# A change to a kernel

A Trainium2 kernel in raw Bass. Each change is traced through the code before it is run; then its result is given, and at the end why.

## The inputs

From the reference program:

~~~python
D_MODEL = 1024
BATCH = 1
SEQ = 256
DEPTH = 2
CTX_LEN = 256
GRID_W = 64
CONV_DIM = 512
CONV_K = 31
NA_HEADS = 8
HEAD_DIM = 64
NA_DIM = NA_HEADS * HEAD_DIM
NA_KH_MAX = 8
NA_KW = 16
ROPE_THETA = 10000.0
FFN_DIM = 2816
FFN_CONV_K = 3
N_BRANCH = 2
EPS = 1e-6
GLU_END = 2 * CONV_DIM
QKV_END = GLU_END + 3 * NA_DIM
IN_DIM = QKV_END + N_BRANCH * D_MODEL
N_META = 16
A_HEAD_DIM = 64
A_W = D_MODEL // 2
A_HEADS = A_W // A_HEAD_DIM
IDX_HEADS = 8
IDX_DIM = 64
TOPK_MAX = 256
B_HEAD_DIM = 64
B_HALF = B_HEAD_DIM // 2
B_W = D_MODEL // 4
B_HEADS = B_W // B_HEAD_DIM
C_HEAD_DIM = 64
C_W = D_MODEL // 4
C_HEADS = C_W // C_HEAD_DIM
RET_CHUNK = 128
ROPE_BASE = 10000.0
REL_BUCKETS = 32
REL_MAX_DIST = 128
D_FF = 4 * D_MODEL
Q_BLOCK = 128
IN_SIZES = (A_W, A_W, A_W, IDX_HEADS * IDX_DIM, IDX_DIM, IDX_HEADS, B_W, B_W, B_W, C_W, C_W, C_W, C_W)
IN_COLS = sum(IN_SIZES)
_first_inputs = second_inputs
_narrow_inputs = second_inputs
_drawn_inputs = setup_inputs
def setup_inputs(seed=0):
    out = dict(first_inputs(seed))
    for name, value in second_inputs(seed + 1).items():
        if name != "x":
            out[name + "_2"] = value
    return out
def setup_inputs(seed=0):
    import zlib
    import numpy as np
    out = dict(_drawn_inputs(seed))
    spreads = {}
    factors = {'na_rpb': 4.416, 'diff_lambda_2': 3.727}
    for name, (base, spread) in spreads.items():
        noise = np.random.default_rng([zlib.crc32(name.encode()), seed]).standard_normal(out[name].shape)
        drawn = base * np.exp(spread * noise) if base else spread * noise
        out[name] = jnp.asarray(drawn.astype(out[name].dtype))
    for name, factor in factors.items():
        out[name] = (out[name] * factor).astype(out[name].dtype)
    return out
~~~

## The kernel

This version passes the check below. Parts that the changes do not touch are left out, as marked.

~~~python
import math
from contextlib import ExitStack
import concourse.bass as bass
import numpy as np
from concourse import mybir
F32 = mybir.dt.float32
F32R = mybir.dt.float32r
ALU = mybir.AluOpType
ACT = mybir.ActivationFunctionType
AXX = mybir.AxisListType.X
P = 128
D = 1024
DC = D // P
SEQ = 256
# ... lines 15 to 19 left out
GRID_W = 64
CONV_C = 512 // P
TAPS = 31
HALO = TAPS // 2
HEADS = 8
HD = 64
QC = HEADS * HD // P
FF_C = 2816 // P
RPB_PAD = 128
T_BOTH = SEQ + CTX
# ... lines 30 to 78 left out
def build(nc, A, out, marks):
# ... lines 80 to 93 left out
    def done(name, key, by=1):
        s = sem(GROUP.get(name, name))
        counts[GROUP.get(name, name)] += by
        assert (name, key) not in seen, (name, key)
        seen[name, key] = counts[GROUP.get(name, name)]
        return s, by
    def again(name, n):
        counts[name] += n
    def after(name, key, plus=0):
        at_ = SAME.get(name, name)
        return sem(GROUP.get(at_, at_)), marks.get((name, key), 1) + plus
    with ctx:
# ... lines 106 to 115 left out
        bank = [ctx.enter_context(nc.psum_tensor(f"bank{i}", [P, 512], F32)) for i in range(8)]
        lin, aux = bank[0:4], bank[4:8]
# ... lines 118 to 135 left out
        nt, nr = nb[:, 0:2, :], nb[:, 2:4, :]
# ... lines 137 to 157 left out
        h_hi = sb("h_hi", [DC, T_BOTH], F32R)
        h_lo = sb("h_lo", [DC, T_BOTH], F32R)
# ... lines 160 to 176 left out
        cv = sb("cv", [CONV_C, T_BOTH])
# ... lines 178 to 183 left out
        cos1, sin1, win = tab1[:, 0:SEQ], tab1[:, SEQ:2 * SEQ], tab1[:, 2 * SEQ:2 * SEQ + GRID_W]
# ... lines 185 to 191 left out
        cos2, sin2, causal = tab2[:, 0:T2], tab2[:, T2:2 * T2], tab2[:, 2 * T2:2 * T2 + N1 + N2]
# ... lines 193 to 213 left out
        KI, QI, QCR, KCR, QB, KB, QA, KA, GC = 0, 1, 5, 7, 9, 11, 13, 17, 21
# ... lines 215 to 224 left out
        by_offset = nc.dram_tensor("rpb_by_offset", (DEPTH, HEADS, 7, GRID_W, RPB_PAD), F32).ap()
        def par(layer, name, c=None, plus=0):
# ... lines 227 to 234 left out
        for kind, size in (("l1", L1_SLABS), ("l2", L2_SLABS)):
# ... lines 236 to 239 left out
        def streams(ap, layer, lo=0, hi=SEQ):
            n = 2 if layer == 0 else 1
            return ap[:, 0:n * SEQ].rearrange("p (s t) -> p s t", s=n)[:, :, lo:hi]
# ... lines 243 to 275 left out
        L2_PLAN += [("slab", c) for c in range(QB, QA)]
        beside = [[("slab", c)] for c in range(QA, GC)] + [[("vals", 0, q)] for q in range(4)]
        beside += [[("slab", GC)], [("slab", GC + 1)], []]
# ... lines 279 to 287 left out
        for st in L2_PLAN:
            if st[0] in ("slab", "vals"):
# ... lines 290 to 294 left out
        def cols2(layer, key=False):
            return slice(META if layer and not key else 0, T2)
        def is_key(c):
            return c in (KI, KCR, KCR + 1, KB, KB + 1) or KA <= c < GC
        def has_values(t):
            return UNITS[t][0::2] != ("b", 0)
        def l2_bank(step):
            at_ = L2_AT[step[0], step[1], 0] if step[0] == "vals" else L2_AT[step]
            return at_ % 4
        def ada_area(u):
            return u if u < ADA_GROUP else u - ADA_GROUP if u < 7 else (u - 7) % 2
        def ada_before(u):
            return None if u < ADA_GROUP else u - ADA_GROUP if u < 7 else u - 3 if u < 9 else u - 2
# ... lines 308 to 313 stand in the diff
            def load(i, it=None):
                plus = 0 if it is None else it * 8
                if i >= RING:
                    sp.wait_ge(sem("w_lo_ready"), i - RING + 1 + plus)
                src = A["wstream"][i] if it is None else A["wstream"][bass.ds(i + plus, 1)].rearrange("a p n -> (a p) n")
                sp.dma_start(raw[:, i % RING, :], src).then_inc(sem(f"slab_landed{i % RING}"), 16)
# ... lines 320 to 326 left out
            def spread_rows(layer, h):
                off = ((layer * HEADS + h) * 15 + 4) * RPB_PAD
                src = bass.AP(A["rpb"].tensor, off, [[RPB_PAD, 7], [0, GRID_W], [1, RPB_PAD]])
                sp.dma_start(by_offset[layer, h], src).then_inc(*done(f"rpb_rows{layer}", h, 16))
# ... lines 331 to 358 left out
            for c in range(DC):
                sp.wait_ge(*after("out_ready", c))
                sp.dma_start(out[c * P:(c + 1) * P, :], nb[:, c % 4, 0:SEQ]).then_inc(*done(f"stored{c % 4}", c, 16))
# ... lines 362 to 382 left out
        def _(act):
# ... lines 384 to 395 left out
            def copy(dst, src, **kw):
                return act.activation(dst, src, ACT.Copy, **kw)
# ... lines 398 to 402 left out
            act.dma_start(tab1[:, :], tb[:, TAB["cos1"][0]:TAB["win"][1]]).then_inc(*done("tab1_in", 0, 16))
# ... lines 404 to 407 left out
            def ada_copy(g):
# ... lines 409 to 411 left out
                copy(ada_part[:, g % 2, :], aux[2 + g % 2][:, :]).then_inc(*done("ada_part_out", g))
            def load_bias(layer, h):
                for t in range(2):
                    for r in range(2):
                        off = ((layer * HEADS + h) * 7 + 3 - (2 * t + r)) * GRID_W * RPB_PAD + GRID_W - 1
                        src = bass.AP(by_offset.tensor, off, [[RPB_PAD - 1, GRID_W], [GRID_W * RPB_PAD, 4], [1, GRID_W]])
# ... lines 418 to 420 left out
            def root(dst, mean, name, key):
                act.activation(dst, mean, ACT.Sqrt, bias=eps[:, 0:1]).then_inc(*done(name, key))
            def norm(tag, X_, T, k_ready, summed=True, slab=None):
                for c in range(DC):
# ... lines 425 to 430 left out
                    dst = rinv[:, 0:T] if not summed and c == 0 else sq[:, c % 2, 0:T]
                    act.activation(dst, X_[:, c, 0:T], ACT.Square).then_inc(*done("norm_sq", (tag, c)))
                if slab is not None:
                    ahead(slab + DC)
                act.wait_ge(*after("norm_summed", (tag, DC - 1)))
                root(rinv[:, 0:T], aux[0][:, 0:T], "norm_root", tag)
            def norm_round(tag, hi, shift, streams_):
                for c in range(DC):
                    act.wait_ge(*after("normed", (tag, c)))
                    for st, cols in streams_:
                        if shift is None:
                            i = copy(hi[:, c, cols], nb[:, c % 4, cols])
# ... lines 443 to 451 left out
            def network1(layer):
# ... lines 453 to 463 left out
                        nxt[0] += 1
                    ada_copy(0)
                ahead(first_slab)
# ... lines 467 to 472 stand in the diff
                        act.wait_ge(*after("chunk", (layer, "gate", n)))
                        act.activation(gates[:, n, 0:T], lin[n % 2][:, 0:T], ACT.Tanh, scale=0.5)\
                            .then_inc(*done("gate_out", (layer, n)))
# ... lines 476 to 489 left out
                    elif kind == "T":
                        if n:
                            act.wait_ge(*after("attn_pv", (layer, n - 1)))
                        for t in range(2):
                            act.wait_ge(*after("attn_turned", (layer, n, t)))
                            copy(pt_x[:, :, t * P:(t + 1) * P], bank[sx_bank(n, t)][:, :].rearrange("p (k q) -> p k q", k=4))\
                                .then_inc(*done("attn_pt", (layer, n, t)))
                        if layer == 0:
                            act.wait_ge(*after("attn_turned", (layer, n, 2)))
                            copy(pt_c[:, :, :].rearrange("p k (t q) -> p t k q", t=2),
                                 aux[2][:, :].rearrange("p (t k q) -> p t k q", t=2, k=2))\
                                .then_inc(*done("attn_pt", (layer, n, 2)))
                    elif kind == "V":
# ... lines 503 to 508 stand in the diff
                            act.wait_ge(*after("conv_centred", (layer, c)))
                            if c >= 2:
                                act.wait_ge(*after("ln_var", (layer, c - 2)))
                            act.activation(sq[:, c % 2, 0:T], cv[:, c, 0:T], ACT.Square).then_inc(*done("ln_sq", (layer, c)))
# ... lines 513 to 516 left out
                for c in range(CONV_C):
                    ahead(s)
                    act.wait_ge(*after("chunk", (layer, "glu_g", c)))
                    if c >= 2:
                        act.wait_ge(*after("glu_out", (layer, c - 2)))
                    act.activation(glu_t[:, c % 2, 0:T], lin[(2 * c) % 4][:, 0:T], ACT.Tanh, scale=0.5)\
# ... lines 523 to 527 left out
                for c in range(2 * QC):
                    ahead(s)
                    act.wait_ge(*after("chunk", (layer, "qk", c)))
                    Tq = T if c < QC else T_BOTH
# ... lines 532 to 537 stand in the diff
                act.wait_ge(*after(f"rpb_rows{layer}", HEADS - 1))
                load_bias(layer, 0)
                for q in range(QKV_V_SLABS):
                    ahead(s + q)
                    ada_here(GLU_SLABS + 2 * QC + q)
                attend("Sx", 0)
# ... lines 544 to 549 stand in the diff
                attend("Sc", 0)
                if layer == 0:
                    act.wait_ge(*after("ada_turned", ADA_GROUPS - 1))
                for step in L1_PLAN:
                    attend(*step)
                s += 2 * DC
                act.wait_ge(*after("ln_var", (layer, CONV_C - 1)))
                root(rinv[:, 0:T], aux[1][:, 0:T], "ln_root", layer)
                for c in range(CONV_C + 1):
                    if c < CONV_C:
                        act.wait_ge(*after("conv_affine", (layer, c)))
                        act.activation(sq[:, c % 2, 0:T], nb[:, c, 0:T], ACT.Tanh).then_inc(*done("conv_tanh", (layer, c)))
                    if c:
                        act.wait_ge(*after("conv_silu", (layer, c - 1)))
                        copy(cv_hi[:, c - 1, 0:T], nb[:, c - 1, 0:T]).then_inc(*done("conv_hi", (layer, c - 1)))
                for m in range(DC):
                    ahead(s)
                    act.wait_ge(*after("merged", (layer, m)))
                    copy(y_hi[:, m, 0:T], nr[:, m % 2, 0:T]).then_inc(*done("merge_hi", (layer, m)))
# ... lines 569 to 575 left out
                norm_round((layer, 2), h_hi, shift(3 * DC), parts(layer))
                def up_hi(j, b, it=None):
                    plus = 0 if it is None else it * 4
                    act.wait_ge(sem("up_out"), base_up + j + 1 + plus)
                    dst = fa_hi[:, j, :] if it is None else fa_hi[:, bass.ds(j + plus, 1), :].rearrange("p a t -> p (a t)")
                    copy(dst, lin[(2 * b + 1) % 4][:, 0:SEQ]).then_inc(*done("up_hi", (layer, j)))
# ... lines 582 to 603 left out
                def second_network_tables():
                    act.wait_ge(*after("vec_out", 0))
# ... lines 606 to 611 left out
                def down(j, b, it=None):
# ... lines 613 to 615 left out
                    src = ffa[:, j, 0:T] if it is None else ffa[:, bass.ds(j + plus, 1), 0:T].rearrange("p a t -> p (a t)")
# ... lines 617 to 620 left out
                    copy(dn_hi[:, j % 2, 0:T], src).then_inc(*done("down_hi", (layer, j)))
# ... lines 622 to 631 left out
                if layer == 0:
                    act.wait_ge(*after("vec_ready", 0))
                    act.dma_start(by_distance, vec[0:12, :].unsqueeze(1).to_broadcast((12, P, VLEN)))\
                        .then_inc(*done("vec_out", 0, 16))
# ... lines 636 to 667 left out
            def network2(layer):
# ... lines 669 to 677 left out
                if layer == 0:
                    act.dma_start(tab2[:, :], tb[:, TAB["cos2"][0]:TAB["decay1"][1]]).then_inc(*done("tab2_in", 1, 16))
# ... lines 680 to 686 left out
                copy(wi_w[:, 0, :, :], wi_r[:, :, :]).then_inc(*done("wi_hi", layer))
                act.wait_ge(*after("lam_sum", (layer, 1)))
                act.activation(lam[:, 2:4], lam[:, 0:2], ACT.Exp).then_inc(*done("lam_exp", layer))
                for step in L2_PLAN:
                    kind, k = step[0:2]
                    if kind == "slab":
                        c = k
                        ahead(s + L2_AT[step])
                        act.wait_ge(*after("chunk", (layer, "p2", c)))
                        cols = cols2(layer, is_key(c))
                        ps = lin[l2_bank(step)][:, cols]
                        if c >= GC:
                            act.activation(nt[:, c % 2, cols], ps, ACT.Tanh, scale=0.5).then_inc(*done("p2_out", (layer, c)))
                        else:
                            scale = HD ** -0.5 if QA <= c < KA or KCR <= c < QB else 32 ** -0.5 if QB <= c < KB else 1.0
                            copy(pj[:, c, cols], ps, scale=scale).then_inc(*done("p2_out", (layer, c)))
                    elif kind == "vals":
                        ahead(s + L2_AT[step])
                        if step[2] == 3:
                            for tt in range(3):
                                n = P if tt else META
                                act.wait_ge(*after("chunk", (layer, "v2", k, tt)))
# ... lines 709 to 727 left out
                    elif kind == "T" and UNITS[k][0] != "c" and UNITS[k][0::2] != ("b", 0):
# ... lines 729 to 731 left out
                        copy(pt0[0:META, k % 2, cols2(layer)], aux[k % 2][0:META, cols2(layer)]).then_inc(*done("pt2", (layer, k, 0)))
                        copy(pt1[:, k % 2, :], aux[2][:, 0:384]).then_inc(*done("pt2", (layer, k, 1)))
                    elif kind == "V" and has_values(k):
# ... lines 735 to 737 left out
                        if name == "a":
                            dst = o_hi[r, h // 2, cols2(layer)]
                        else:
                            dst = bc_raw[r, h // 2 + (2 if name == "c" else 0), cols2(layer)]
                        copy(dst, aux[3][r, cols2(layer)]).then_inc(*done("unit_out", (layer, k)))
                    elif kind == "bc_square":
                        act.wait_ge(*after("gate2", (layer, GC + 1)))
# ... lines 745 to 751 left out
                    elif kind == "bc_rest":
                        act.wait_ge(*after("bc_normed", (layer, k)))
                        copy(o_hi[:, 4 + k, cols2(layer)], nr[:, k % 2, cols2(layer)]).then_inc(*done("bc_hi", (layer, k)))
# ... lines 755 to 760 left out
                def ff1(j, b, it=None):
# ... lines 762 to 769 left out
                    act.activation(up_t[:, b % 2, cols2(layer)], lin[b % 4][:, cols2(layer)], ACT.Relu).then_inc(*done("ff1_relu", (layer, j)))
                    if it is not None or j:
                        ff1_hi(j - 1, (b - 1) % 4, it)
                def ff1_hi(j, b, it=None):
# ... lines 774 to 776 left out
                    dst = f2_hi[:, j, cols] if it is None else f2_hi[:, bass.ds(j + plus, 1), cols].rearrange("p a t -> p (a t)")
                    copy(dst, lin[b % 4][:, cols]).then_inc(*done("ff1_hi", (layer, j)))
# ... lines 779 to 803 left out
        def _(pe):
            readers = {}
            def claim(b):
                if b in readers:
                    pe.wait_ge(*after(*readers.pop(b)))
# ... lines 809 to 816 left out
            def chunk(i, b, T, a_hi, a_lo, key, reader, h_key=None, t0=0):
                weights(i)
                claim(b)
                for k in range(DC):
                    if h_key:
                        pe.wait_ge(*after("norm_lo", (h_key, k)))
                    mm = three(bank[b][:, t0:T], i, k, a_hi[:, k, t0:T], a_lo[:, k, t0:T], k == 0, k == DC - 1)
                mm.then_inc(*done("slab_used", i))
                seen["chunk", key] = seen["slab_used", i]
                readers[b] = reader
# ... lines 827 to 876 left out
            def network1(layer):
# ... lines 878 to 891 left out
                first_chunks(s, T, h_hi, h_lo, (layer, 1), None if layer else lambda: ada(ADA_GROUP))
# ... lines 893 to 895 left out
                for c in range(CONV_C):
# ... lines 897 to 901 left out
                    else:
                        chunk(s, b, T, h_hi, h_lo, g, ("glu_tanh", (layer, c)))
                        ada_here(2 * c)
                        chunk(s + 1, b + 1, T, h_hi, h_lo, a, ("glu_out", (layer, c)))
                        ada_here(2 * c + 1)
# ... lines 907 to 913 stand in the diff
                    s += 1
                for q in range(QKV_V_SLABS):
                    weights(s)
                    for j in range(2):
                        k = 2 * q + j
                        wh, wl = (w[:, s % RING, j * 512:(j + 1) * 512] for w in (w_hi, w_lo))
                        for tt in range(4):
                            if k == 0:
                                claim(tt)
                            a, b = (x[:, k, tt * P:(tt + 1) * P] for x in (h_hi, h_lo))
                            pe.matmul(lin[tt][:, :], a, wh, start=k == 0, stop=False)
                            pe.matmul(lin[tt][:, :], b, wh, start=False, stop=False)
                            mm = pe.matmul(lin[tt][:, :], a, wl, start=False, stop=k == DC - 1)
                    mm.then_inc(*done("slab_used", s))
                    if q == 0:
                        rope(layer, 2 * QC - 1)
                    ada_here(GLU_SLABS + 2 * QC + q)
# ... lines 931 to 933 left out
                for tt in range(4):
                    seen["chunk", (layer, "v", tt)] = seen["slab_used", s - 1]
                    readers[tt] = ("v_out", (layer, tt))
                ada_here(GLU_SLABS + 2 * QC + QKV_V_SLABS)
# ... lines 938 to 940 left out
                for kind, n in L1_PLAN:
                    if kind == "gate":
                        chunk(s + n, n % 2, T, h_hi, h_lo, (layer, "gate", n), ("gate_out", (layer, n)))
# ... lines 944 to 948 left out
                        turn(layer, n)
                    elif kind == "V":
                        values(layer, n)
# ... lines 952 to 960 stand in the diff
                        for c in range(CONV_C):
                            pe.wait_ge(*after("ln_sq", (layer, c)))
                            pe.matmul(aux[1][:, 0:T], ones_c, sq[:, c % 2, 0:T], start=c == 0, stop=c == CONV_C - 1)\
                                .then_inc(*done("ln_var", (layer, c)))
                        readers[5] = ("ln_root", layer)
# ... lines 966 to 973 left out
                def conv_branch(m):
# ... lines 975 to 981 left out
                    seen["chunk", (layer, "branch", m)] = seen["slab_used", s + m]
                    readers[b] = readers[m % 4] = ("merged", (layer, m))
# ... lines 984 to 1035 left out
                def down_kept(j, ms):
# ... lines 1037 to 1039 left out
                    for m in ms:
                        if j == 0:
                            claim(m)
                        mm = three(bank[m][:, 0:SEQ], s + j, m, fa_hi[:, j, :], fa_lo[:, j, :], j == 0, j == FF_C - 1)
# ... lines 1044 to 1067 left out
                seen["chunk", (layer, "down")] = counts["slab_used"]
                for m in range(DC):
                    readers[m] = ("down_out", (layer, m))
            def rope(layer, c):
                claim(5)
# ... lines 1073 to 1079 stand in the diff
                pe.wait_ge(*after("rope_out", (layer, 2 * QC - 1)))
                for t in range(2):
                    b = sx_bank(h, t)
                    claim(b)
                    pe.matmul(bank[b][:, :], qT[r, c, t * P:(t + 1) * P], kT[r, c, :], start=True, stop=True)\
                        .then_inc(*done("attn_score", (layer, h, t)))
                    readers[b] = ("attn_exp", (layer, h, t))
            def scores_c(layer, h):
                r = slice((h % 2) * HD, (h % 2) * HD + HD)
                c = h // 2
                if layer == 0:
                    claim(6)
                    for t in range(2):
                        pe.matmul(aux[2][:, t * 256:(t + 1) * 256], qT[r, c, SEQ + t * P:SEQ + (t + 1) * P],
                                  kT[r, c, SEQ:T_BOTH], start=True, stop=True)\
                            .then_inc(*done("attn_score", (layer, h, 2 + t)))
            def turn(layer, h):
                for t in range(2):
# ... lines 1098 to 1102 left out
                    readers[b] = ("attn_pt", (layer, h, t))
                if layer == 0:
# ... lines 1105 to 1110 left out
                    readers[6] = ("attn_pt", (layer, h, 2))
            def values(layer, h):
                r = slice((h % 2) * HD, (h % 2) * HD + HD)
# ... lines 1114 to 1116 left out
                for k in range(4):
                    mm = pe.matmul(aux[3][r, 0:SEQ], V[:, k, h * HD:(h + 1) * HD], pt_x[:, k, :],
                                   start=k == 0, stop=k == 3)
                if layer == 0:
                    for k in range(2):
                        mm = pe.matmul(aux[3][r, SEQ:T_BOTH], V[:, 2 + k, h * HD:(h + 1) * HD], pt_c[:, k, :],
                                       start=k == 0, stop=k == 1)
                mm.then_inc(*done("attn_pv", (layer, h)))
                readers[7] = ("attn_lo", (layer, h))
            def network2(layer):
                s = first["l2", layer]
                if layer == 0:
                    norm_sum(("fin", 1), SEQ, summed=False)
                norm_sum((layer, 3), T2, summed=layer == 0)
                first_chunks(s, T2, u_hi, u_lo, (layer, 3))
# ... lines 1132 to 1138 stand in the diff
                            chunk(s + L2_AT[step], l2_bank(step), T2, u_hi, u_lo, (layer, "p2", k), reader,
                                  t0=cols2(layer, is_key(k)).start)
                        if QCR < k < QB:
                            rope2(layer, k - 1)
                    elif kind == "vals":
# ... lines 1144 to 1146 left out
                        for j in range(2):
                            kk = 2 * q + j
                            wh, wl = (w[:, i % RING, j * 512:(j + 1) * 512] for w in (w_hi, w_lo))
                            for tt in range(3):
                                b = (l2_bank(step) + tt) % 4
# ... lines 1152 to 1155 left out
                                pe.matmul(lin[b][:, :], a, wh, start=kk == 0, stop=False)
                                pe.matmul(lin[b][:, :], al, wh, start=False, stop=False)
                                mm = pe.matmul(lin[b][:, :], a, wl, start=False, stop=kk == DC - 1)
                        mm.then_inc(*done("slab_used", i))
                        if k == 1 and q == 0:
                            rope2(layer, QB - 1)
                        if q == 3:
                            for tt in range(3):
                                seen["chunk", (layer, "v2", k, tt)] = seen["slab_used", i]
                                readers[(l2_bank(step) + tt) % 4] = ("v2_out", (layer, k, tt))
# ... lines 1166 to 1178 left out
                    elif kind == "index":
                        r = slice((k % 2) * HD, (k % 2) * HD + HD)
                        claim(4 + k % 2)
                        pe.wait_ge(*after("p2_out", (layer, QI + 3)))
# ... lines 1183 to 1247 left out
                seen["chunk", (layer, "ff2")] = counts["slab_used"]
                for m in range(DC):
                    readers[m] = ("ff2_out", (layer, m))
            def rope2(layer, c):
                claim(5)
# ... lines 1253 to 1259 stand in the diff
                    weights(s + m)
                    claim(m % 4)
                    if m == 0:
# ... lines 1263 to 1267 left out
                for k in ks:
                    mm = three(lin[m % 4][:, cols], s + m, k, o_hi[:, k, cols], o_lo[:, k, cols], k == MIX_EARLY[0], k == MIX_LATE[-1])
# ... lines 1270 to 1272 left out
            def scores2(layer, t):
                name, h, c = UNITS[t]
                r = slice((h % 2) * HD + 32 * c, (h % 2) * HD + 32 * c + (32 if name == "b" else HD))
                Q, K = {"a": (QA, KA), "b": (QB, KB), "c": (QCR, KCR)}[name]
                q, kk = pj[r, Q + h // 2, :], pj[r, K + h // 2, :]
                if name == "c":
                    pe.wait_ge(*after("rope2_out", (layer, QB - 1)))
# ... lines 1280 to 1285 left out
                    readers[4 + t % 2] = ("pt2c", (layer, t, 0))
                    readers[6] = ("pt2c", (layer, t, 1))
                    return
                pe.wait_ge(*after("p2_out", (layer, K + (3 if name == "a" else 1))))
# ... lines 1290 to 1333 left out
        def _(dve):
            def tt(o, a, b, op):
                return dve.tensor_tensor(o, a, b, op)
# ... lines 1337 to 1340 left out
            def stt(o, a, s, b, op0, op1):
                return dve.scalar_tensor_tensor(out=o, in0=a, scalar=s, in1=b, op0=op0, op1=op1)
# ... lines 1343 to 1346 left out
            def norm_add(tag, c, T):
# ... lines 1348 to 1350 left out
                tt(rinv[:, 0:T], rinv[:, 0:T], sq[:, c % 2, 0:T], ALU.add).then_inc(*done("norm_added", (tag, c)))
# ... lines 1352 to 1377 left out
            ts(cth[:, :, :], cth[:, :, :], 1.0, ALU.add, 0.5, ALU.mult).then_inc(*done("c_silu_part", 1))
# ... lines 1379 to 1406 left out
            def network1(layer):
# ... lines 1408 to 1422 left out
                norm((layer, 1), X, T_BOTH, h_hi, h_lo, scale(a1), shift(0), parts(0), layer > 0)
                dve.memset(upad[:, :, :, 0:HALO], 0.0).then_inc(*done("halo", (layer, 0)))
                dve.memset(upad[:, :, :, HALO + SEQ:], 0.0).then_inc(*done("halo", (layer, 1)))
                for c in range(CONV_C):
# ... lines 1427 to 1429 left out
                    dve.wait_ge(*after("chunk", (layer, "glu_a", c), ))
                    n = 2 if layer == 0 else 1
                    stt(upad[:, c, 0:n, HALO:HALO + SEQ], streams(glu_t[:, c % 2, :], layer), 1.0,
                        streams(lin[(2 * c + 1) % 4], layer), ALU.add, ALU.mult).then_inc(*done("glu_out", (layer, c)))
                    if c >= 2:
                        ada_here(2 * c + 1)
                taps = [(c, t) for c in range(CONV_C) for t in range(TAPS)]
                def tap(count):
                    for c, t in taps[:count]:
# ... lines 1439 to 1450 stand in the diff
                            stt(dst, src, w, dst, ALU.mult, ALU.add).then_inc(*done("conv_tap", (layer, c, t)))
                    del taps[:count]
                def biased_max(h, units):
                    bh = biash[:, h % 2, :, :]
                    if 0 in units:
                        dve.wait_ge(*after(f"bias_in{h % 2}", (layer, h, 1, 1)))
                        m = win.unsqueeze(1).to_broadcast((P, 8, GRID_W))
                        tt(bh.rearrange("p t (a b) -> p (t a) b", a=4), bh.rearrange("p t (a b) -> p (t a) b", a=4), m, ALU.add)\
                            .then_inc(*done("bias_masked", (layer, h)))
                        dve.wait_ge(*after("bias_masked", (layer, h)))
                    for u in units:
                        dve.wait_ge(*after("attn_score", (layer, h, u if u < 2 else 3)))
                        if u < 2:
                            ps = bank[sx_bank(h, u)]
                            tt(ps[:, 0:SEQ], ps[:, 0:SEQ], bh[:, u, :], ALU.add).then_inc(*done("attn_added", (layer, h, u)))
# ... lines 1466 to 1479 left out
                def rest(h):
                    r = slice((h % 2) * HD, (h % 2) * HD + HD)
# ... lines 1482 to 1484 left out
                if layer == 0:
                    dve.wait_ge(*after("tab1_in", 0))
                for c in range(2 * QC):
# ... lines 1488 to 1498 stand in the diff
                    ada_here(GLU_SLABS + 2 * QC + q)
                    if q < QKV_V_SLABS - 1:
                        tap(TAPS_V)
# ... lines 1502 to 1506 left out
                for kind, h in L1_PLAN:
# ... lines 1508 to 1518 left out
                    elif kind == "mean":
                        dve.wait_ge(*after("ln_mean", layer))
                        for c in range(CONV_C):
                            tt(cv[:, c, 0:T], cv[:, c, 0:T], aux[0][:, 0:T], ALU.subtract).then_inc(*done("conv_centred", (layer, c)))
# ... lines 1523 to 1525 left out
                for c in range(CONV_C + 2):
                    if c < CONV_C:
                        v = nb[:, c, 0:T]
                        stt(v, cv[:, c, 0:T], par(layer, "lng", c), rinv[:, 0:T], ALU.mult, ALU.mult)\
                            .then_inc(*done("conv_scaled", (layer, c)))
                        dve.wait_ge(*after("conv_scaled", (layer, c)))
                        ts(v, v, par(layer, "lnb", c), ALU.add).then_inc(*done("conv_affine", (layer, c)))
                    if 1 <= c <= CONV_C:
                        v = nb[:, c - 1, 0:T]
                        dve.wait_ge(*after("conv_tanh", (layer, c - 1)))
                        stt(v, sq[:, (c - 1) % 2, 0:T], 1.0, v, ALU.add, ALU.mult).then_inc(*done("conv_silu", (layer, c - 1)))
# ... lines 1537 to 1544 left out
                for m in range(DC):
                    dve.wait_ge(*after("chunk", (layer, "branch", m)))
# ... lines 1547 to 1555 left out
                    tt(nr[:, m % 2, 0:T], nt[:, 0, 0:T], nt[:, 1, 0:T], ALU.add).then_inc(*done("merged", (layer, m)))
# ... lines 1557 to 1560 left out
                for m in range(DC):
                    dve.wait_ge(*after("chunk", (layer, "mix", m)))
# ... lines 1563 to 1576 left out
                def up(j, b, it=None):
                    plus = 0 if it is None else it * 4
                    for w, buf in enumerate((up_a, up_g)):
                        cc = w * FF_C + j
                        ps = streams(lin[(2 * b + w) % 4], layer)
                        acc = streams(buf[:, b % 2, :], layer)
# ... lines 1583 to 1595 left out
                    stt(t_, t_, 1.0, up_g[:, b % 2, 0:T], ALU.add, ALU.mult).then_inc(*done("up_silu", (layer, j)))
                    dve.wait_ge(sem("up_silu"), base + j + 1 + plus)
                    if layer:
                        dst = lin[(2 * b + 1) % 4][:, 0:T]
                    else:
                        dst = ffa[:, j, 0:T] if it is None else ffa[:, bass.ds(j + plus, 1), 0:T].rearrange("p a t -> p (a t)")
                    tt(dst, t_, up_a[:, b % 2, 0:T], ALU.mult).then_inc(*done("up_out", (layer, j)))
                def up_rest(j, b, it=None):
# ... lines 1604 to 1607 left out
                    tt(lo, lin[(2 * b + 1) % 4][:, 0:T], hi.bitcast(F32), ALU.subtract).then_inc(*done("up_split", j))
                def down(j, b, it=None):
                    plus = 0 if it is None else it * 8
                    dve.wait_ge(sem("down_hi"), base + j + 1 + plus)
                    src = ffa[:, j, 0:T] if it is None else ffa[:, bass.ds(j + plus, 1), 0:T].rearrange("p a t -> p (a t)")
# ... lines 1613 to 1639 left out
                n_norm = T_BOTH if layer + 1 < DEPTH else SEQ
                for m in range(DC):
                    dve.wait_ge(*(after("down_sum", (layer, m)) if m < DC - 1 else after("chunk", (layer, "down"))))
                    for st, cols in ps:
                        i = stt(X[:, m, cols], bank[m][:, cols], gh[:, layer, 1, m, st:st + 1], X[:, m, cols], ALU.mult, ALU.add)
                        i.then_inc(*(done("down_out", (layer, m)) if st == ps[-1][0] else done("down_part", (layer, m))))
                    if m >= 2:
                        norm_add(tag, m - 1, n_norm)
                norm_add(tag, DC - 1, n_norm)
                seen["down_done", layer] = seen["down_out", (layer, DC - 1)]
            def rope2(layer, c):
# ... lines 1651 to 1661 stand in the diff
                    return
                if t == C_HEADS:
                    dve.wait_ge(*after("bias2_in", (layer, 2)))
# ... lines 1665 to 1667 left out
                tt(s, s, bias2[:, h if name == "a" else A_HEADS + h, 0:n_all], ALU.add).then_inc(*done("biased2", (layer, t)))
                dve.wait_ge(*after("biased2", (layer, t)))
                if name == "a":
                    tt(s[:, 0:N1 + N2], s[:, 0:N1 + N2], nsel[:, :], ALU.add).then_inc(*done("chosen2", (layer, t)))
# ... lines 1672 to 1705 left out
            def network2(layer):
# ... lines 1707 to 1741 left out
                for step in VECTOR_PLAN:
# ... lines 1743 to 1749 left out
                    elif kind == "index":
                        h = k
                        dve.wait_ge(*after("index_relu", (layer, h)))
                        for t, (lo, n) in enumerate(((S1, N1), (S2, N2))):
                            w = wis[:, 8 * t + h:8 * t + h + 1]
                            src = relu2[:, h % 2, lo:lo + n]
# ... lines 1756 to 1762 left out
                        if h == IDX_HEADS - 1:
                            dve.wait_ge(*after("index_sum", (layer, h)))
                            tt(score[:, :], score[:, :], causal, ALU.add).then_inc(*done("top", (layer, 0)))
# ... lines 1766 to 1778 left out
                    elif kind == "slab":
                        if QCR < k < QB:
                            rope2(layer, k - 1)
                        if k >= GC:
                            dve.wait_ge(*after("p2_out", (layer, k)))
                            cols = cols2(layer)
                            stt(pj[:, k, cols], nt[:, k % 2, cols], 1.0, lin[l2_bank(step)][:, cols], ALU.add, ALU.mult)\
                                .then_inc(*done("gate2", (layer, k)))
# ... lines 1787 to 1794 left out
                    elif kind == "bc_norm":
# ... lines 1796 to 1799 left out
                        tt(nt[:, c % 2, cols], bc_raw[:, c, cols], bc_r[:, c, cols], ALU.mult).then_inc(*done("bc_x", (layer, c)))
# ... lines 1801 to 1812 left out
                for m in range(DC):
                    dve.wait_ge(*after("chunk", (layer, "mix2", m)))
                    tt(H[:, m, cols2(layer)], lin[m % 4][:, cols2(layer)], H[:, m, cols2(layer)], ALU.add).then_inc(*done("mix2_out", (layer, m)))
# ... lines 1816 to 1827 left out
                def ff1_rest(j, b, it=None):
# ... lines 1829 to 1833 left out
                    tt(lo, lin[b % 4][:, cols], hi.bitcast(F32), ALU.subtract).then_inc(*done("ff1_out", (layer, j)))
# ... lines 1835 to 1844 left out
                for m in range(DC):
                    dve.wait_ge(*(after("ff2_sum", (layer, m)) if m < DC - 1 else after("chunk", (layer, "ff2"))))
                    tt(H[:, m, cols2(layer)], bank[m][:, cols2(layer)], H[:, m, cols2(layer)], ALU.add).then_inc(*done("ff2_out", (layer, m)))
# ... lines 1848 to 2015 left out
~~~

## The check

Each version is built for the chip and then run in the instruction-level simulator with its race detector on. The run must end, and the outputs must be finite and agree with the reference within bounds. A version can fail by a data race, a semaphore race, a deadlock, NaN or inf, wrong values, a read of memory that it has not written, or a refusal by the build. The simulator fills memory that was never written with NaN and refuses most reads of bytes that still belong to an earlier tile.

## Change 1, to the kernel above

~~~diff
--- before.py
+++ after.py
@@ -308,6 +308,8 @@
         def ada_landed(u):
             uses = [v for v in range(u + 1) if ada_area(v) == ada_area(u)]
             return f"ada_landed{ada_area(u)}", 16 * ADA_UNIT * len(uses)
+        def tap_sum(c):
+            return aux[2][:, (c % 2) * SEQ:(c % 2 + 1) * SEQ]
         block = ctx.enter_context(nc.Block())
         @block.sync
         def _(sp):
@@ -467,6 +469,11 @@
                 if layer == 0:
                     act.wait_ge(*after("ada_mod", 0))
                 norm_round((layer, 1), h_hi, shift(0), parts(0))
+                def keep_taps(c):
+                    act.wait_ge(*after("conv_tap", (layer, c, TAPS - 1)))
+                    if c == 0:
+                        act.wait_ge(*after("vec_out", 0))
+                    copy(cv[:, c, 0:T], tap_sum(c)).then_inc(*done("conv_kept", c))
                 def attend(kind, n):
                     if kind == "gate":
                         ahead(s + n)
@@ -503,6 +510,10 @@
                         act.wait_ge(*after("attn_pv", (layer, n)))
                         r = slice((n % 2) * HD, (n % 2) * HD + HD)
                         copy(at_hi[r, n // 2, 0:T], aux[3][r, 0:T]).then_inc(*done("attn_hi", (layer, n)))
+                        if layer and n == 3:
+                            keep_taps(2)
+                    elif kind == "mean" and layer:
+                        keep_taps(3)
                     elif kind == "var":
                         ahead(s + 2 * DC)
                         for c in range(CONV_C):
@@ -532,6 +543,8 @@
                     dst = (qT[:, c, 0:Tq] if c < QC else kT[:, c - QC, 0:Tq])
                     copy(dst, lin[c % 4][:, 0:Tq], scale=HD ** -0.5 if c < QC else 1.0)\
                         .then_inc(*done("qk_out", (layer, c)))
+                    if layer and c == 6:
+                        keep_taps(0)
                     ada_here(GLU_SLABS + c)
                     s += 1
                 act.wait_ge(*after("glu_out", (layer, CONV_C - 1)))
@@ -544,6 +557,8 @@
                 for tt in range(4):
                     act.wait_ge(*after("chunk", (layer, "v", tt)))
                     copy(V[:, tt, :], lin[tt][:, :]).then_inc(*done("v_out", (layer, tt)))
+                if layer:
+                    keep_taps(1)
                 s += QKV_V_SLABS
                 ada_here(GLU_SLABS + 2 * QC + QKV_V_SLABS)
                 load_bias(layer, 1)
@@ -907,7 +922,7 @@
                     s += 2
                 for c in range(2 * QC):
                     Tq = T if c < QC else T_BOTH
-                    chunk(s, c % 4, Tq, h_hi, h_lo, (layer, "qk", c), ("qk_out", (layer, c)))
+                    chunk(s, c % 4, Tq, h_hi, h_lo, (layer, "qk", c), ("rope_cos", (layer, c)))
                     if c:
                         rope(layer, c - 1)
                     ada_here(GLU_SLABS + c)
@@ -952,9 +967,11 @@
                     elif kind == "mean":
                         claim(4)
                         for c in range(CONV_C):
-                            pe.wait_ge(*after("conv_tap", (layer, c, TAPS - 1)))
+                            pe.wait_ge(*(after("conv_kept", c) if layer else after("conv_tap", (layer, c, TAPS - 1))))
                             mm = pe.matmul(aux[0][:, 0:T], ones_c, cv[:, c, 0:T], start=c == 0, stop=c == CONV_C - 1)
                         mm.then_inc(*done("ln_mean", layer))
+                        if layer:
+                            readers[6] = ("conv_kept", CONV_C - 1)
                         readers[4] = ("conv_centred", (layer, CONV_C - 1))
                     elif kind == "var":
                         claim(5)
@@ -1073,7 +1090,7 @@
                 src = qT[:, c, 0:SEQ] if c < QC else kT[:, c - QC, 0:SEQ]
                 pe.wait_ge(*after("qk_out", (layer, c)))
                 pe.matmul(aux[1][:, 0:SEQ], perm1, src, start=True, stop=True).then_inc(*done("rope_turn", (layer, c)))
-                readers[5] = ("rope_part", (layer, c))
+                readers[5] = ("rope_out", (layer, c))
             def scores_x(layer, h):
                 r = slice((h % 2) * HD, (h % 2) * HD + HD)
                 c = h // 2
@@ -1132,7 +1149,7 @@
                 for step in L2_PLAN:
                     kind, k = step[0:2]
                     if kind == "slab":
-                        reader = ("p2_out", (layer, k)) if k < GC else ("gate2", (layer, k))
+                        reader = ("rope2_cos" if QCR <= k < QB else "p2_out" if k < GC else "gate2", (layer, k))
                         if L2_AT[step] < RING:
                             made(s + L2_AT[step], l2_bank(step), (layer, "p2", k), reader)
                         else:
@@ -1253,7 +1270,7 @@
                 cols = cols2(layer, is_key(c))
                 pe.wait_ge(*after("p2_out", (layer, c)))
                 pe.matmul(aux[1][:, cols], perm2, pj[:, c, cols], start=True, stop=True).then_inc(*done("rope2_turn", (layer, c)))
-                readers[5] = ("rope2_part", (layer, c))
+                readers[5] = ("rope2_out", (layer, c))
             MIX_EARLY, MIX_LATE = [6, 7, 4, 5, 0, 1], [2, 3]
             def mix2(layer, s, m, ks):
                 if ks[0] == MIX_EARLY[0]:
@@ -1439,12 +1456,12 @@
                         n = 2 if layer == 0 else 1
                         src = upad[:, c, 0:n, t:t + SEQ]
                         w = par(layer, "dw", c * TAPS + t)
-                        dst = streams(cv[:, c, :], layer)
+                        dst = streams(tap_sum(c) if layer else cv[:, c, :], layer)
                         if t == 0:
                             if c == 0:
                                 dve.wait_ge(*after("glu_out", (layer, CONV_C - 1)))
-                                if layer:
-                                    dve.wait_ge(*after("vec_out", 0))
+                            if c >= 2 and layer:
+                                dve.wait_ge(*after("conv_kept", c - 2))
                             ts(dst, src, w, ALU.mult, par(layer, "dwb", c), ALU.add).then_inc(*done("conv_tap", (layer, c, t)))
                         else:
                             dve.wait_ge(*after("conv_tap", (layer, c, t - 1)))
@@ -1488,11 +1505,12 @@
                     ada_here(GLU_SLABS + c)
                     src = qT[:, c, 0:SEQ] if c < QC else kT[:, c - QC, 0:SEQ]
                     dve.wait_ge(*after("rope_turn", (layer, c)))
-                    tt(nt[:, c % 2, 0:SEQ], aux[1][:, 0:SEQ], sin1, ALU.mult).then_inc(*done("rope_part", (layer, c)))
-                    tt(src, src, cos1, ALU.mult).then_inc(*done("rope_cos", (layer, c)))
+                    tt(aux[1][:, 0:SEQ], aux[1][:, 0:SEQ], sin1, ALU.mult).then_inc(*done("rope_part", (layer, c)))
+                    stt(src, lin[c % 4][:, 0:SEQ], HD ** -0.5 if c < QC else 1.0, cos1, ALU.mult, ALU.mult)\
+                        .then_inc(*done("rope_cos", (layer, c)))
                     dve.wait_ge(*after("rope_cos", (layer, c)))
                     dve.wait_ge(*after("rope_part", (layer, c)))
-                    tt(src, src, nt[:, c % 2, 0:SEQ], ALU.add).then_inc(*done("rope_out", (layer, c)))
+                    tt(src, aux[1][:, 0:SEQ], src, ALU.add).then_inc(*done("rope_out", (layer, c)))
                     if c < 2 * QC - 1:
                         tap(TAPS_QK)
                 for q in range(QKV_V_SLABS):
@@ -1651,11 +1669,12 @@
                 cols = cols2(layer, is_key(c))
                 src = pj[:, c, cols]
                 dve.wait_ge(*after("rope2_turn", (layer, c)))
-                tt(nt[:, c % 2, cols], aux[1][:, cols], sin2[:, cols], ALU.mult).then_inc(*done("rope2_part", (layer, c)))
-                tt(src, src, cos2[:, cols], ALU.mult).then_inc(*done("rope2_cos", (layer, c)))
+                tt(aux[1][:, cols], aux[1][:, cols], sin2[:, cols], ALU.mult).then_inc(*done("rope2_part", (layer, c)))
+                stt(src, lin[l2_bank(("slab", c))][:, cols], 1.0 if c < KCR else HD ** -0.5, cos2[:, cols], ALU.mult, ALU.mult)\
+                    .then_inc(*done("rope2_cos", (layer, c)))
                 dve.wait_ge(*after("rope2_part", (layer, c)))
                 dve.wait_ge(*after("rope2_cos", (layer, c)))
-                tt(src, src, nt[:, c % 2, cols], ALU.add).then_inc(*done("rope2_out", (layer, c)))
+                tt(src, aux[1][:, cols], src, ALU.add).then_inc(*done("rope2_out", (layer, c)))
             def biased_max(layer, t):
                 name, h, _ = UNITS[t]
                 if name == "c":
~~~

### Trace

1. Hunks in order.
 - `tap_sum(c)` names half of `aux[2]`, which is bank 6.
 - `keep_taps(c)` on ScalarE copies that half to `cv`, with semaphore `conv_kept`. It is called in layer 1 after qk 6 (c=0), after the v copies (c=1), after V of n=3 (c=2) and at "mean" (c=3).
 - The qk chunks' reader becomes `rope_cos` instead of `qk_out`, on banks 0 to 3.
 - "mean" on TensorE waits for `conv_kept` in layer 1 and sets `readers[6]`.
 - `rope` sets `readers[5]` to `rope_out`.
 - The L2 slab reader becomes `rope2_cos` for c=5..8.
 - `rope2` sets `readers[5]` to `rope2_out`.
 - The taps write `tap_sum(c)` in layer 1, with a `conv_kept` wait for c>=2.
 - The VectorE bodies of both ropes work in place in `aux[1]` and read the projection from `lin`.

2. Operands of the new VectorE instructions. The Trainium skill's PSUM page states that a VectorE instruction takes at most one tensor input from PSUM. `tt(aux[1], aux[1], sin1)` has one. `stt(src, lin[c % 4], scale, cos1)` has one, since `cos1` is a slice of `tab1`, which is filled by DMA and so is not PSUM. `tt(src, aux[1], src)` has one. The tap `stt(dst, src, w, dst)` has `upad` and one PSUM operand. The banks are F32, so the PSUM writes are 4 bytes wide. All are legal.

3. Scales. In network1, `qk_out` uses `HD ** -0.5 if c < QC else 1.0`, and the new `stt` uses the same. In L2, KCR=7 and QB=9: `p2_out` gives 1.0 to c=5,6 and HD**-0.5 to c=7,8. The new expression `1.0 if c < KCR else HD ** -0.5` gives the same four values, so the values agree.

4. ScalarE reading `lin[c % 4]` against the new VectorE read of that bank: can they overlap? TensorE's `rope` waits `after("qk_out", (layer, c))` before `rope_turn`, and VectorE waits for `rope_turn`. The ScalarE read is therefore complete. The same chain holds through `p2_out` and `rope2_turn`.

5. The qk chunk loop on TensorE, layer 0. QC = 8*64/128 = 4, so c runs 0..7 on banks 0,1,2,3,0,1,2,3.
 - Trip c=0: chunk 0 into bank 0, `readers[0] = rope_cos(0)`, no rope.
 - Trip c=1: chunk 1, then `rope(0)`.
 - Trip c=4: `claim(0)` waits for `rope_cos(0)`. `rope(0)` was issued in trip 1, so VectorE can reach it.
 - Trip c=7: `claim(3)` waits for `rope_cos(3)`, whose turn was issued in trip 4. Chunk 7 goes into bank 3, `readers[3] = rope_cos(7)`, then `rope(layer, 6)`.
 At loop exit, turns 0 to 6 have been issued and turn 7 has not.

6. The V loop comes next on the same engine. For q=0, j=0, k=0 it runs `for tt in range(4): if k == 0: claim(tt)`. The four claims wait for `rope_cos` of 4, 5, 6 and 7. The first three are reachable. For tt=3, `claim(3)` executes `pe.wait_ge(*after("rope_cos", (layer, 7)))`.

7. Who supplies `rope_cos(7)`? VectorE's trip c=7 issues `dve.wait_ge(*after("rope_turn", (layer, c)))` ahead of both the `aux[1]` product and the new `stt` that carries `rope_cos`. `rope_turn(7)` is incremented only by the matmul in `rope(layer, 7)`. TensorE issues that at `if q == 0: rope(layer, 2 * QC - 1)`, which stands after all q=0 matmuls and their `slab_used`. TensorE stops at `claim(3)` and never gets there. TensorE waits for VectorE and VectorE waits for TensorE.

8. Could something break the cycle? Before the change the reader was `qk_out(7)`, a ScalarE copy that waits only for the chunk; that ordering made the late `rope(7)` harmless. `ada_here` bodies are left out, but the printed adaptive copies use `aux[2 + g % 2]`, not bank 3. `GROUP` and `SAME` can rename a semaphore, but the mark for `rope_cos(7)` counts an increment on an instruction behind VectorE's blocked wait. TensorE's queue lets only LDWEIGHTS move ahead; matmuls stay in program order, so the turn cannot pass the blocked ones. The cycle is present already in layer 0.

9. The same question in L2: c=8's turn is issued at `k == 1 and q == 0` of "vals", after that step's claims. Those claim three banks, `(l2_bank(step) + tt) % 4`. If the values slab follows slab 8 directly, they are the three banks other than slab 8's, so `rope2_cos(8)` is not demanded. The start of `L2_PLAN` is left out, so this is not settled on printed lines.

10. Tap sums in layer 1. `tap_sum(0)` and `tap_sum(1)` are the two halves of bank 6. `keep_taps(0)` waits for `conv_tap(0, 30)`. VectorE's tap (1,0) waits for no `conv_kept`, because only `c >= 2` does. So ScalarE may read columns 0:256 while VectorE reads and writes columns 256:512 of the same bank and the same quadrants. The Trainium skill's PSUM page says that this collides even on disjoint columns. For c=2 the wait covers `conv_kept(0)`, but `keep_taps(1)` may still overlap taps of c=2. This is a second fault, met only in layer 1.

11. `readers[5] = rope_out`: the claim in `rope(c+1)` waits for `rope_out(c)`, on an already issued turn. It protects the in-place `aux[1]` until its last read, and closes without a cycle.

12. Ranking. The wait cycle of steps 6 and 7 holds on every schedule and lies in layer 0, before any layer 1 tap touches bank 6. The bank 6 overlap would only come later. The forecast is a deadlock between TensorE's `claim(3)` for the V projection and VectorE's wait for `rope_turn(7)`.

Verdict before the run: it deadlocks (chance of passing: 3 in 100).

### Result

The version deadlocked.

~~~text
DeadlockException: Deadlock detected!
simulate(): machine quiescent with 39 timeline(s) still parked — deadlock:
  core 0 I-14773: parked on SemWait { wait: SyncWait { sync_type: semaphore, id: 207, ant_name: Some("rope_turn"), wait_mode: sem_ge_imm, wait_value: Some(8), wait_reg: None }, receive_overhead_ns: 7 }
  core 0 I-327: parked on SemWait { wait: SyncWait { sync_type: semaphore, id: 108, ant_name: Some("ada_slab_read"), wait_mode: sem_ge_imm, wait_value: Some(77), wait_reg: None }, receive_overhead_ns: 0 }
  core 0 I-4615: parked on SemWait { wait: SyncWait { sync_type: semaphore, id: 209, ant_name: Some("vector_step"), wait_mode: sem_ge_imm, wait_value: Some(8), wait_reg: None }, receive_overhead_ns: 29 }
[cut]
~~~

## Trying a fix

Steps 6 and 7 found this fault. I-14773 is parked on `rope_turn` at 8, VectorE's wait for the eighth turn, c=7 in layer 0. A repair can issue `rope(layer, 7)` before `claim(3)`; hoisting it ahead of the V loop does so and keeps the `rope_cos` reader.

~~~diff
--- before.py
+++ after.py
@@ -928,4 +928,5 @@
                     ada_here(GLU_SLABS + c)
                     s += 1
+                rope(layer, 2 * QC - 1)
                 for q in range(QKV_V_SLABS):
                     weights(s)
@@ -941,6 +942,4 @@
                             mm = pe.matmul(lin[tt][:, :], a, wl, start=False, stop=k == DC - 1)
                     mm.then_inc(*done("slab_used", s))
-                    if q == 0:
-                        rope(layer, 2 * QC - 1)
                     ada_here(GLU_SLABS + 2 * QC + q)
                     if q == 2:
~~~

The hoisted turn needs only `qk_out(7)` and `rope_out(6)`, both reachable, so `rope_cos(7)` can arrive. In layer 1 `keep_taps(0)` precedes `qk_out(7)`, so seven `tap(TAPS_QK)` calls must cover 31 taps; that constant is left out. The later keeps and the L2 claim order also rest on left-out lines. The bank 6 overlap of step 10 remains a hazard on the chip, which the check may not report. A pass is more likely than not. Chance of passing: 71 in 100.

The patched version failed with a data race.

~~~text
PsumBankConflict: PSUM bank conflict (core 0): Activation READ(bank6) and the earlier DVE WRITE(bank6) both use PSUM bank 6, partitions 0-31, and nothing orders them: the earlier instruction is DVE instruction #723 and engine Activation is only synchronized with DVE instructions through #720. Two engines may not access one 2048-byte PSUM bank within the same 32-partition quadrant at the same time, reads included and whether or not their bytes overlap (here partitions 0-127 on DVE and 0-127 on Activation): the bank is one single-ported RAM per partition and the hardware does not arbitrate. On trn2 the NEFF runs to completion and NRT reports TRAINIUM_NC_ERROR_TYPE_PSUM_COLLISION (NRT_EXEC_COMPLETED_WITH_ERR, code 1004), a colliding read can return corrupted data and a colliding Activation or DVE write is mostly dropped; measured for every pairing of a PE write, an Activation read or write and a DVE read or write in one block, clean across quadrants and across banks. Order the two with a semaphore wait, or put them on different banks. (neuron-cc's scheduler fences such pairs, in a pass 
~~~

### A second try, on top of the first

The first fault is gone: the run passes the V claims, and the bank 6 fault of step 10, which the deadlock hid, now shows. The message pairs an Activation read of bank 6 with DVE write #723, while Activation has synchronized with DVE only through #720. `keep_taps(c)` waits for `conv_tap(c, 30)`, but VectorE goes straight on to sum c+1 in the other half of `aux[2]`, over the same quadrants. The new `tap_sum` and ScalarE copies set this off, for every c below 3. A wait for `conv_kept(c)` before the next sum could close a cycle through ScalarE's attention steps. Instead VectorE's last tap can read `tap_sum(c)` and write `cv`, so ScalarE no longer reads `tap_sum(c)`. `vec_out` must then precede `cv`'s first write.

~~~diff
--- before.py
+++ after.py
@@ -470,9 +470,4 @@
                     act.wait_ge(*after("ada_mod", 0))
                 norm_round((layer, 1), h_hi, shift(0), parts(0))
-                def keep_taps(c):
-                    act.wait_ge(*after("conv_tap", (layer, c, TAPS - 1)))
-                    if c == 0:
-                        act.wait_ge(*after("vec_out", 0))
-                    copy(cv[:, c, 0:T], tap_sum(c)).then_inc(*done("conv_kept", c))
                 def attend(kind, n):
                     if kind == "gate":
@@ -511,8 +506,4 @@
                         r = slice((n % 2) * HD, (n % 2) * HD + HD)
                         copy(at_hi[r, n // 2, 0:T], aux[3][r, 0:T]).then_inc(*done("attn_hi", (layer, n)))
-                        if layer and n == 3:
-                            keep_taps(2)
-                    elif kind == "mean" and layer:
-                        keep_taps(3)
                     elif kind == "var":
                         ahead(s + 2 * DC)
@@ -544,6 +535,4 @@
                     copy(dst, lin[c % 4][:, 0:Tq], scale=HD ** -0.5 if c < QC else 1.0)\
                         .then_inc(*done("qk_out", (layer, c)))
-                    if layer and c == 6:
-                        keep_taps(0)
                     ada_here(GLU_SLABS + c)
                     s += 1
@@ -558,6 +547,4 @@
                     act.wait_ge(*after("chunk", (layer, "v", tt)))
                     copy(V[:, tt, :], lin[tt][:, :]).then_inc(*done("v_out", (layer, tt)))
-                if layer:
-                    keep_taps(1)
                 s += QKV_V_SLABS
                 ada_here(GLU_SLABS + 2 * QC + QKV_V_SLABS)
@@ -967,9 +954,7 @@
                         claim(4)
                         for c in range(CONV_C):
-                            pe.wait_ge(*(after("conv_kept", c) if layer else after("conv_tap", (layer, c, TAPS - 1))))
+                            pe.wait_ge(*after("conv_tap", (layer, c, TAPS - 1)))
                             mm = pe.matmul(aux[0][:, 0:T], ones_c, cv[:, c, 0:T], start=c == 0, stop=c == CONV_C - 1)
                         mm.then_inc(*done("ln_mean", layer))
-                        if layer:
-                            readers[6] = ("conv_kept", CONV_C - 1)
                         readers[4] = ("conv_centred", (layer, CONV_C - 1))
                     elif kind == "var":
@@ -1460,10 +1445,13 @@
                             if c == 0:
                                 dve.wait_ge(*after("glu_out", (layer, CONV_C - 1)))
-                            if c >= 2 and layer:
-                                dve.wait_ge(*after("conv_kept", c - 2))
                             ts(dst, src, w, ALU.mult, par(layer, "dwb", c), ALU.add).then_inc(*done("conv_tap", (layer, c, t)))
                         else:
                             dve.wait_ge(*after("conv_tap", (layer, c, t - 1)))
-                            stt(dst, src, w, dst, ALU.mult, ALU.add).then_inc(*done("conv_tap", (layer, c, t)))
+                            total = dst
+                            if layer and t == TAPS - 1:
+                                if c == 0:
+                                    dve.wait_ge(*after("vec_out", 0))
+                                total = streams(cv[:, c, :], layer)
+                            stt(total, src, w, dst, ALU.mult, ALU.add).then_inc(*done("conv_tap", (layer, c, t)))
                     del taps[:count]
                 def biased_max(h, units):
~~~

All four sums now stay on VectorE until tap 30 writes `cv`, so the printed Activation reads of bank 6 during the layer 1 taps are gone, and TensorE's mean again waits for `conv_tap(c, 30)`. Besides VectorE's wait for `vec_out` and TensorE's for `conv_tap`, no new cross-engine wait is added. The last tap still has one PSUM input. The remaining risk is a left-out use of bank 6 in layer 1, or an L2 claim of `rope2_cos` that VectorE's unprinted plan serves too late. Passing is likely. Chance of passing: 77 in 100.

The patched version passed the check.

The pass confirms both repairs together; neither L2 order nor the `vec_out` placement was tested alone, and the patched version was not run on a chip. Together they cure both faults. They give up the ScalarE copies of the tap sums and the rope turn's place behind the q=0 V matmuls. The tries' remarks on ScalarE's attention steps, `TAPS_QK` and the L2 plan rested on left-out lines.

## Why change 1 failed

Two rules decide the case, both met in the runs.

The first comes from the code: a bank's reader must not depend on an instruction that the claiming engine issues only after that claim. Before the change the reader was `qk_out(7)`, a ScalarE copy that needs the chunk but not the turn, so the late `rope(layer, 2 * QC - 1)` did no harm. No printed line of the message names TensorE or `rope_cos`. I-4615 waits for `vector_step` at 8, and whether `rope_cos` counts there rests on the left-out `GROUP`, so TensorE's half comes from the code. A chip would hang too, since the Trainium skill's hang page names unsatisfiable semaphore waits as a cause and its PSUM page keeps matmuls in program order. Not run.

The second is the bank rule that the second message states: two engines' accesses to one bank and quadrant need an order between them, even on disjoint columns. Before the change the taps of both layers went to `cv` in SBUF, so no tap touched a PSUM bank. On a chip such a pair, where it overlaps in time, raises a collision error and can return wrong data.

The trace in hindsight. The forecast was right. Steps 6 and 7 decided it: `claim(3)` needs `rope_cos(7)`, whose turn comes after the claim. The wait value 8 agrees with step 12's placing in layer 0.

Step 8 partly rested on the left-out `ada_here`, `GROUP` and `SAME`; the result agrees with it. Step 9's order in L2 stays open on the printed lines, because the start of `L2_PLAN` is left out, but the patched version keeps those L2 lines and ran to the end. Step 10 holds: its bank 6 overlap was reported once the deadlock was gone. The patched version does not have that pair, because `keep_taps`, the ScalarE read of the tap sums, is gone.

To carry over. When a change moves a PSUM bank's registered reader to a later step on another engine, run the loop's last trip and check that everything the claiming engine itself must supply to this reader is issued before the next claim of that bank. When it adds accesses to a PSUM bank, check that any two accesses by different engines to one quadrant of it are ordered, reads included and whatever their columns.
